# A change to a kernel

A Trainium2 kernel in raw Bass. Each change is traced through the code before it is run; then its result is given, and at the end why.

## The inputs

From the reference program:

~~~python
D_MODEL = 1024
BATCH = 1
SEQ = 1024
DEPTH = 1
N_META = 16
BLK = 128
WINDOW = 128
ROPE_THETA = 10000.0
EPS = 1e-6
NEG_INF = -1e30
SWA_HQ = 8
SWA_HKV = 2
SWA_G = SWA_HQ // SWA_HKV
SWA_DH = 64
DIFF_H = 8
DIFF_DQ = 32
DIFF_DV = 2 * DIFF_DQ
IN_WIDTHS = (SWA_HQ * SWA_DH, SWA_HKV * SWA_DH, SWA_HKV * SWA_DH,
             DIFF_H * 2 * DIFF_DQ, DIFF_H * 2 * DIFF_DQ, DIFF_H * DIFF_DV)
IN_WIDTH = 2304
MIX_WIDTH = SWA_HQ * SWA_DH + DIFF_H * DIFF_DV
N_EXPERTS = 32
TOP_K = 4
D_FF = D_MODEL
SWIGLU_LIMIT = 7.0
SWIGLU_ALPHA = 1.702
MOE_BLK = 128
kernel_name = "hymba_swa_sink_diffattn_gptoss_moe"
_drawn_inputs = setup_inputs
def setup_inputs(seed: int = 0) -> dict:
    key = jax.random.key(seed)
    ks = jax.random.split(key, 24)
    f32 = jnp.float32
    def nrm(k, shape, s):
        return jax.random.normal(k, shape, f32) * s
    def gain(k, shape):
        return 1.0 + 0.05 * jax.random.normal(k, shape, f32)
    return {
        "x": nrm(ks[0], (BATCH, SEQ, D_MODEL), 1.0),
        "meta_tokens": nrm(ks[1], (N_META, D_MODEL), 1.0),
        "g_attn": gain(ks[2], (DEPTH, D_MODEL)),
        "w_in": nrm(ks[3], (DEPTH, D_MODEL, IN_WIDTH), D_MODEL ** -0.5),
        "g_q_swa": gain(ks[4], (DEPTH, SWA_DH)),
        "g_k_swa": gain(ks[5], (DEPTH, SWA_DH)),
        "g_q_diff": gain(ks[6], (DEPTH, DIFF_DQ)),
        "g_k_diff": gain(ks[7], (DEPTH, DIFF_DQ)),
        "sink_swa": nrm(ks[8], (DEPTH, SWA_HQ), 0.5),
        "lambda_q1": nrm(ks[9], (DEPTH, DIFF_DQ), 0.1),
        "lambda_k1": nrm(ks[10], (DEPTH, DIFF_DQ), 0.1),
        "lambda_q2": nrm(ks[11], (DEPTH, DIFF_DQ), 0.1),
        "lambda_k2": nrm(ks[12], (DEPTH, DIFF_DQ), 0.1),
        "g_diff_head": gain(ks[13], (DEPTH, DIFF_DV)),
        "w_out": nrm(ks[14], (DEPTH, MIX_WIDTH, D_MODEL), MIX_WIDTH ** -0.5),
        "g_ffn": gain(ks[15], (DEPTH, D_MODEL)),
        "w_router": nrm(ks[16], (DEPTH, D_MODEL, N_EXPERTS), D_MODEL ** -0.5),
        "b_router": nrm(ks[17], (DEPTH, N_EXPERTS), 0.01),
        "w_mlp1": nrm(ks[18], (DEPTH, N_EXPERTS, D_MODEL, 2 * D_FF), D_MODEL ** -0.5),
        "b_mlp1": nrm(ks[19], (DEPTH, N_EXPERTS, 2 * D_FF), 0.02),
        "w_mlp2": nrm(ks[20], (DEPTH, N_EXPERTS, D_FF, D_MODEL), D_FF ** -0.5),
        "b_mlp2": nrm(ks[21], (DEPTH, N_EXPERTS, D_MODEL), 0.02),
    }
def setup_inputs(seed=0):
    import zlib
    import numpy as np
    out = dict(_drawn_inputs(seed))
    spreads = {}
    factors = {'g_q_swa': 5.522,
     'g_k_swa': 3.717,
     'sink_swa': 8.0,
     'lambda_q2': 3.492,
     'b_mlp1': 5.73,
     'b_mlp2': 6.584}
    for name, (base, spread) in spreads.items():
        noise = np.random.default_rng([zlib.crc32(name.encode()), seed]).standard_normal(out[name].shape)
        drawn = base * np.exp(spread * noise) if base else spread * noise
        out[name] = __import__('jax').numpy.asarray(drawn.astype(out[name].dtype))
    for name, factor in factors.items():
        out[name] = (out[name] * factor).astype(out[name].dtype)
    return out
~~~

## The kernel

This version passes the check below. Parts that the changes do not touch are left out, as marked.

~~~python
import math
from contextlib import ExitStack
import numpy as np
import concourse.bass as bass
from concourse import mybir
F32 = mybir.dt.float32
F32R = mybir.dt.float32r
I32 = mybir.dt.int32
U32 = mybir.dt.uint32
ALU = mybir.AluOpType
ACT = mybir.ActivationFunctionType
AX = mybir.AxisListType
P = 128
D = 1024
KC = D // P
SEQ = 1024
NT = SEQ // P
N_META = 16
KEYS = SEQ + N_META
EPS = 1e-6
EPS_HEAD = 1e-5
HQ, HKV, DH = 8, 2, 64
G = HQ // HKV
HD, DQ, DV = 8, 32, 64
LAMBDA_INIT = 0.8 - 0.6 * math.exp(0.0)
QA, KA, VA, QD, KD, VD, IN_W = 0, 512, 640, 768, 1280, 1792, 2304
R_KA, R_QD, R_KD, R_W = 512, 640, 1152, 1664
RC = R_W // P
N_EXP, TOP_K = 32, 4
# ... lines 30 to 32 left out
JOB = 2 * P
FEW = P // 2
MAX_JOBS = N_EXP + SEQ * TOP_K // JOB - 1
NJ = 64
NEG = -1e30
def chained(eng, sem):
    n = [0]
    def step(ins):
        n[0] += 1
        ins.then_inc(sem, 1)
        eng.wait_ge(sem, n[0])
    return step
# ... lines 45 to 51 stand in the diff
        def sem(n):
            used.append(nc.alloc_semaphore(n + "_in"))
# ... lines 54 to 78 stand in the diff
        table = sb("rope_gain", [P, 2, 2, T * DH])
        sq = sb("sq", [P, GW])
        qn = sb("qn", [P, 2, GW])
        t1 = sb("t1", [P, GW])
        t2 = sb("t2", [P, GW])
        ro = sb("ro", [P, 2, GW])
# ... lines 85 to 94 left out
        w_landed = [sem(f"w_landed{k}") for k in range(RAW)]
        w_hi, w_lo, w_used = sem("w_hi_split"), sem("w_lo_split"), sem("w_used")
        x_sem = [sem(f"x_landed{i}") for i in range(2)]
        first_landed, const_landed, consts_set = sem("first_landed"), sem("const_landed"), sem("consts_set")
        ss_done, std_done, rs_done, u_done = sem("ss_done"), sem("std_done"), sem("rs_done"), sem("u_done")
        ut_ps, uhi_done, ulo_done = sem("u_transposed"), sem("ut_hi_done"), sem("ut_lo_done")
        proj_ps, proj_out = sem("proj_ready"), sem("proj_copied")
        sq_done, hs_done, hstd_done = sem("head_squares"), sem("head_sums"), sem("head_std")
        qn_done, table_done, t1_done, t2_done, ro_done = (sem("qn_done"), sem("table_done"), sem("t1_done"),
# ... lines 104 to 111 stand in the diff
            w = 2 * DH if c0 == KA else c1 - c0
            return rows[t], w, d, gain, (0 if d == DH else 2 * 32)
        def rope_gain(i, part):
            r, w, d = heads(i)[0:3]
            g, t = items[i]
            return table[0:r, g % 2, part, t * d:(t + 1) * d].unsqueeze(1).broadcast_to((r, w // d, d))
# ... lines 118 to 121 left out
        def cols(i):
            t = items[i][1]
            return slice(t * P, t * P + rows[t])
# ... lines 125 to 131 left out
        block = ctx.enter_context(nc.Block())
        @block.sync
        def _(sp):
            def load_x(t):
                if t >= 2:
                    sp.wait_ge(u_done, t - 1)
                src = a["x"][0, t * P:(t + 1) * P, :] if t < NT else a["meta_tokens"][:, :]
                sp.dma_start(xs[0:rows[t], t % 2, :], src).then_inc(x_sem[t % 2], 16)
            def load_w(p):
                g, k = divmod(p, KC)
                c0, c1 = groups[g][0:2]
                if p >= RAW:
                    sp.wait_ge(w_lo, p - RAW + 1)
                sp.dma_start(raw[:, p % RAW, 0:c1 - c0], a["w_in"][0, k * P:(k + 1) * P, c0:c1]
                             ).then_inc(w_landed[p % RAW], 16)
            def store(i):
                h, (g, t) = i - FH, items[i]
                r, w = heads(i)[0:2]
                c = groups[g][2] // P
                sp.wait_ge(hi_done, h + 1)
                sp.wait_ge(lo_done, h + 1)
# ... lines 153 to 158 stand in the diff
            for p in range(RAW):
                load_w(p)
            load_x(1)
            for p in range(RAW, KC):
                load_w(p)
            sp.dma_start(rope[:, 0:NT, :], a["rope"][0:SEQ, :].rearrange("(t p) n -> p t n", p=P)
                         ).then_inc(const_landed, 16)
            sp.wait_ge(rope_set, 1)
            sp.dma_start(rope[0:N_META, NT, :], a["rope"][SEQ:KEYS, :]).then_inc(const_landed, 16)
            for i, n in enumerate(("g_q_swa", "g_k_swa")):
                sp.dma_start(gains[:, i, :], a[n][0, :].partition_broadcast(P)).then_inc(const_landed, 16)
            for i, n in enumerate(("g_q_diff", "g_k_diff")):
                sp.dma_start(gaind[:, i, :], a[n][0, :].partition_broadcast(P)).then_inc(const_landed, 16)
# ... lines 172 to 174 left out
            for m in range(NI + 4):
                if m + 3 < T:
                    load_x(m + 3)
                for p in late(m) if m < NI else ():
                    if p + RAW < NP:
# ... lines 180 to 187 stand in the diff
                r = rows[t]
                act.wait_ge(x_sem[t % 2], 16 * (t // 2 + 1))
                if t >= 1:
                    act.wait_ge(ut_ps, t)
                act.activation(us[0:r, :], xs[0:r, t % 2, :], ACT.Square, accum_out=ss[0:r, t:t + 1]).then_inc(ss_done, 1)
# ... lines 193 to 196 left out
            def high_w(p):
                w = groups[p // KC][1] - groups[p // KC][0]
                act.wait_ge(w_landed[p % RAW], 16 * (p // RAW + 1))
                g, k = divmod(p, KC)
                if k >= KC - LATE and g:
# ... lines 202 to 208 stand in the diff
                act.copy(ut_hi[:, :, t * P:t * P + r], ptu[:, :, :].rearrange("p b (c n) -> p (b c) n", n=P)[:, :, 0:r]
                         ).then_inc(uhi_done, 1)
            def evict(i):
                g, t = items[i]
                r, w = rows[t], groups[g][1] - groups[g][0]
                act.wait_ge(proj_ps, i + 1)
                if g == 0:
                    act.copy(v_all[0:r, t, 128:640], pp[0:r, i % 4, 0:512]).then_inc(proj_out, 1)
# ... lines 217 to 260 left out
        def _(dve):
# ... lines 262 to 264 left out
            def norm(t):
# ... lines 266 to 271 left out
                dve.scalar_tensor_tensor(out=us[0:r, :], in0=xs[0:r, t % 2, :], scalar=rs[0:r, t:t + 1],
                                         in1=g_sb[0:r, :], op0=ALU.mult, op1=ALU.mult).then_inc(u_done, 1)
# ... lines 274 to 280 stand in the diff
                dve.wait_ge(uhi_done, t + 1)
                n = slice(t * P, t * P + r)
                dve.tensor_tensor(ut_lo[:, :, n], ptu[:, :, :].rearrange("p b (c n) -> p (b c) n", n=P)[:, :, 0:r],
                                  ut_hi[:, :, n].bitcast(F32), ALU.subtract).then_inc(ulo_done, 1)
# ... lines 285 to 353 left out
        def _(pool):
# ... lines 355 to 357 left out
            def make_table(g):
                d, gain = groups[g][3:5]
# ... lines 360 to 383 left out
        def _(pe):
            def transpose_u(t):
# ... lines 386 to 391 left out
                ins.then_inc(ut_ps, 1)
            def transpose_qk(i):
# ... lines 394 to 398 left out
                for c in range(w // P):
                    ins = pe.transpose(ptq[:, h % 2, c * P:c * P + r], ro[0:r, h % 2, c * P:(c + 1) * P], ident[0:r, 0:r])
                ins.then_inc(qk_ps, 1)
            def products(i, k0, k1):
                g, t = items[i]
# ... lines 404 to 415 stand in the diff
                    ins.then_inc(proj_ps, 1)
            pe.wait_ge(first_landed, 16 * 2)
            transpose_u(0)
            for m in range(NI + 2):
                if m < NI:
                    g, t = items[m]
                    if g == 0:
                        pe.wait_ge(ulo_done, t + 1)
                    if m >= 4:
# ... lines 425 to 427 left out
                        else:
                            pe.wait_ge(qn_done, h + 1)
                            if items[m - 4][0] == NG - 1:
                                pe.wait_ge(proj_out, FH + m - 3 - first_of[NG - 1])
                    products(m, 0, KC // 2)
                    if g == 0 and t + 1 < T:
                        transpose_u(t + 1)
                    products(m, KC // 2, KC)
# ... lines 436 to 441 stand in the diff
        self.raw = ctx.enter_context(nc.sbuf_tensor("raw_first", [P, self.SLOTS, 2048], F32, side="right"))
        self.landed = [ctx.enter_context(nc.semaphore(f"w_landed{i}")) for i in range(self.SLOTS)]
    def w_out(self):
        return self.raw[:, :, :].rearrange("p s (k n) -> p (s k) n", n=D)
    def load(self, sp, a):
        w1 = a["w_mlp1"][0, 0].rearrange("(h k p) n -> h p k n", h=2, p=P)
        for k in range(self.SLOTS):
            n0 = (0, D)[k // 2]
            sp.dma_start(self.raw[:, k, :].rearrange("p (k n) -> p k n", n=512), w1[k % 2, :, :, n0:n0 + 512]
                         ).then_inc(self.landed[k], 16)
class BiasRows:
    HIGH, LOW = slice(N_EXP, 2 * N_EXP), slice(2 * N_EXP, 3 * N_EXP)
    def __init__(self, nc, ctx):
        sb = lambda n, s, d=F32: ctx.enter_context(nc.sbuf_tensor(n, s, d))
        self.ident = sb("ident5", [P, P])
        self.dense = sb("dense_gates", [P, NT, 3, N_EXP])
        self.b2_p = sb("b2_parts", [3 * N_EXP, D], F32R)
class RouteWeights:
    LOADS = 8
    def __init__(self, nc, ctx, first):
        sb = lambda n, s, d=F32: ctx.enter_context(nc.sbuf_tensor(n, s, d, side="right"))
        self.nc = nc
        self.first = first
        self.w_sb = first.w_out()
        self.wr = sb("w_router_sb", [P, KC, N_EXP])
        self.br = sb("b_router_sb", [P, N_EXP])
        self.gd = sb("g_head_sb", [P, DV])
        self.gf = sb("g_ffn_sb", [P, D])
        self.cst = sb("cst", [P, C_W])
        self.ones = sb("ones", [P, P])
        self.landed = ctx.enter_context(nc.semaphore("route_landed"))
    def load(self, sp, a):
        landed = self.landed
        sp.dma_start(self.cst[:, :], a["consts"][:, :]).then_inc(landed, 16)
        sp.dma_start(self.gd[:, :], a["g_diff_head"][0, :].partition_broadcast(P)).then_inc(landed, 16)
        for c in range(2):
            sp.dma_start(self.w_sb[:, 4 * c:4 * c + 4, :],
                         a["w_out"][0, 512 * c:512 * c + 512, :].rearrange("(k p) n -> p k n", p=P)).then_inc(landed, 16)
        sp.dma_start(self.gf[:, :], a["g_ffn"][0, :].partition_broadcast(P)).then_inc(landed, 16)
        sp.dma_start(self.br[:, :], a["b_router"][0, :].partition_broadcast(P)).then_inc(landed, 16)
        with self.nc.allow_non_contiguous_dma("128 byte rows, once"):
# ... lines 483 to 492 stand in the diff
        self.const_landed = sem("const_landed2")
        self.st_sem = [sem(f"stack_landed{i}") for i in range(2)]
    def load_small(self, sp, a):
        for i, n in enumerate(("lambda_q1", "lambda_k1", "lambda_q2", "lambda_k2")):
            sp.dma_start(self.lam[:, i, :], a[n][0, :].partition_broadcast(P)).then_inc(self.const_landed, 16)
# ... lines 498 to 507 stand in the diff
        ps = lambda n, s: ctx.enter_context(nc.psum_tensor(n, s, F32))
# ... lines 509 to 515 stand in the diff
        pt = sb("pt", [P, 2, 9, 512])
        ot = sb("ot", [DV, 512])
# ... lines 518 to 522 left out
        s_ps = [ps("s_ps0", [P, 2, 512]), ps("s_ps1", [P, 2, 512])]
        t_ps = ps("t_ps", [P, 2, 512])
        x_ps = ps("x_ps", [P, 512])
# ... lines 526 to 535 left out
        U = HD * NT
        NG = U // 4
        LAG = 7
        STEPS = U + LAG + 2
        block = ctx.enter_context(nc.Block())
# ... lines 541 to 551 left out
        def _(sp):
            weights.load(sp, a)
            for h in range(2, HD):
                sp.wait_ge(scores_ready, 2 * NT * (h - 1))
                stacks.load_head(sp, qk_dram, h)
        @block.scalar
        def _(act):
# ... lines 559 to 601 left out
        def _(dve):
# ... lines 603 to 619 left out
            def maximum(n, i):
                k, at = (2 * n + i) % 4, 2 * (n % NT) + i
# ... lines 622 to 666 left out
        def _(pool):
            pool.wait_ge(lam_done, 1)
            for n in range(U + 1):
                if n < U:
                    h, at = n // NT, 2 * (n % NT)
                    if n >= 2:
                        pool.wait_ge(combined, n - 1)
                    pool.wait_ge(x_copied, use_of[("scores", h)] + 1)
                    pool.tensor_copy(e[:, n % 2, :, SEQ:KEYS], meta_s[:, h % 2, at:at + 2, :]).then_inc(meta_in, 1)
                if n >= 1:
                    u = n - 1
                    pool.wait_ge(inverted, u + 1)
                    if u >= 2:
                        pool.wait_ge(combined, u - 1)
                    pool.tensor_scalar(ratio[:, u % 2:u % 2 + 1], total[:, u % 16, 0:1], inverse[:, u % 16, 1:2], lw[:, 5:6],
                                       ALU.mult, ALU.mult).then_inc(ratio_done, 1)
        @block.tensor
        def _(pe):
            def scores(n, i):
                h, t = n // NT, n % NT
# ... lines 687 to 693 stand in the diff
                if use_of[what] >= 1:
                    pe.wait_ge(x_copied, use_of[what])
            def meta_scores(h):
                pe.wait_ge(st_sem[h % 2], 16 * 8 * (h // 2 + 1))
                free_x(("scores", h))
# ... lines 699 to 705 stand in the diff
                pe.wait_ge(combined, u + 1)
                for g in range(2):
# ... lines 708 to 742 left out
            for n in range(STEPS):
# ... lines 744 to 751 left out
                    scores(n + 1, 0)
                if 2 <= n <= U + 1:
# ... lines 754 to 769 stand in the diff
        mx = sb("mx", [P, 2, G])
        nm = sb("nma", [P, 2, G])
        ls = sb("lsa", [P, 2, G])
        xs = sb("xsink", [P, 2, G])
        rl = sb("rla", [P, 4, G])
        s_ps = ps("sa_ps", [P, 4, 512])
        t_ps = ps("ta_ps", [P, 2, 512])
# ... lines 777 to 785 stand in the diff
        t_ready, t_copied = sem("ta_ready"), sem("ta_copied")
        o_ready, ot_done, ob_ready, ob_done = sem("oa_ready"), sem("ota_done"), sem("ob_ready"), sem("ob_done")
        dve_chain = sem("dve_chain3")
        U = NT * HKV
        bands = [[t + d for d in (-1, 0, 1) if 0 <= t + d < NT] for t in range(NT)]
        which = [0 if t == 0 else 2 if t == NT - 1 else 1 for t in range(NT)]
        nchunk = [len(bands[u // HKV]) + 1 for u in range(U)]
# ... lines 793 to 838 stand in the diff
                t, g = u // HKV, u % HKV
                pe.wait_ge(exp_done, G * (u + 1))
                for c in chunks:
                    n = before[u] + c
                    w = P if c < nchunk[u] - 1 else N_META
# ... lines 844 to 877 left out
        def copy_chunk(op, eng, u, c):
            n = before[u] + c
            w = P if c < nchunk[u] - 1 else N_META
            eng.wait_ge(t_ready, n + 1)
            if n >= 1:
                eng.wait_ge(t_copied, n)
            if u >= 2 and c < 2:
                eng.wait_ge(o_ready, u - 1)
            op(pt[0:w, u % 2, c, :], t_ps[0:w, n % 2, :]).then_inc(t_copied, 1)
# ... lines 887 to 901 stand in the diff
                    dve.tensor_scalar(nm[:, b, :], mx[:, b, :], -1.0, None, ALU.mult).then_inc(nm_done, 1)
                    dve.tensor_tensor(xs[:, b, :], sink[:, g * G:(g + 1) * G], mx[:, b, :], ALU.subtract).then_inc(sink_in, 1)
                if 1 <= n <= U:
                    u = n - 1
                    dve.wait_ge(sink_exp, u + 1)
                    dve.wait_ge(exp_done, G * (u + 1))
                    step(dve.tensor_tensor(ls[:, u % 2, :], ls[:, u % 2, :], xs[:, u % 2, :], ALU.add))
                    dve.reciprocal(rl[:, u % 4, :], ls[:, u % 2, :]).then_inc(rl_done, 1)
                    for c in range(2, nchunk[u]):
                        copy_chunk(dve.tensor_copy, dve, u, c)
                if n >= 3:
                    u = n - 3
                    t, g = u // HKV, u % HKV
                    dve.wait_ge(ob_ready, u + 1)
                    dve.wait_ge(rl_done, u + 1)
                    for j in range(G):
                        hcol = (g * G + j) * DH
                        ins = dve.tensor_scalar(mixed[:, t, hcol:hcol + DH], ob_ps[:, j * DV:(j + 1) * DV],
                                                rl[:, u % 4, j:j + 1], None, ALU.mult)
# ... lines 921 to 927 stand in the diff
                        copy_chunk(act.copy, act, n - 1, c)
                if n < U:
                    b, w = n % 2, width(n)
                    act.wait_ge(nm_done, n + 1)
                    if n >= 2:
                        act.wait_ge(rl_done, n - 1)
                    for j in range(G):
                        act.activation(sm[:, b, j, 0:w], sm[:, b, j, 0:w], ACT.Exp, bias=nm[:, b, j:j + 1],
                                       accum_out=ls[:, b, j:j + 1]).then_inc(exp_done, 1)
                    act.wait_ge(sink_in, n + 1)
                    act.activation(xs[:, b, :], xs[:, b, :], ACT.Exp).then_inc(sink_exp, 1)
                if n >= 2:
                    u = n - 2
                    act.wait_ge(o_ready, u + 1)
                    if u >= 2:
                        act.wait_ge(ob_ready, u - 1)
                    act.copy(ot[:, u % 2, :], o_ps[0:DV, :]).then_inc(ot_done, 1)
def route(nc, a, mixed, gates, picks, jobs, bias, sums, v_dram, slot_dram, weights):
    with ExitStack() as ctx:
        sb = lambda n, s, d=F32: ctx.enter_context(nc.sbuf_tensor(n, s, d))
        sem = lambda n: ctx.enter_context(nc.semaphore(n))
        ps = lambda n, s: ctx.enter_context(nc.psum_tensor(n, s, F32))
        w_sb, wr, br, gd, gf = weights.w_sb, weights.wr, weights.br, weights.gd, weights.gf
        cst, ones, landed = weights.cst, weights.ones, weights.landed
        xs = sb("xs4", [P, 2, D])
# ... lines 953 to 966 left out
        top = sb("top", [P, NT, 8])
# ... lines 968 to 973 left out
        dst = sb("dst", [P, NT, TOP_K])
# ... lines 975 to 1002 left out
        block = ctx.enter_context(nc.Block())
# ... lines 1004 to 1009 left out
        def _(sp):
            def load_x(t):
                if t >= 2:
                    sp.wait_ge(h2_done, 2 * (t - 1))
                sp.dma_start(xs[:, t % 2, :], a["x"][0, t * P:(t + 1) * P, :]).then_inc(x_sem[t % 2], 16)
            load_x(0)
            load_x(1)
            for i in range(3):
                sp.dma_start(b2[i * N_EXP:(i + 1) * N_EXP, :], a["b_mlp2"][0]).then_inc(b2_landed, 16)
            sp.dma_start(bias.ident[:, :], a["consts"][:, C_ID:C_ID + P]).then_inc(b2_landed, 16)
            for t in range(NT):
                sp.wait_ge(h2_done, 2 * (t + 1))
                sp.dma_start(sums[t * P:(t + 1) * P, :], h2[:, t % 2, :]).then_inc(h2_sem[t % 2], 16)
                if t + 2 < NT:
                    load_x(t + 2)
                if t == 1:
                    sp.wait_ge(wo_high, 8)
                    sp.wait_ge(wo_low, 8)
                    weights.first.load(sp, a)
                sp.wait_ge(v_done, t + 1)
                sp.dma_start(v_dram[t * P:(t + 1) * P, :], vs[:, t % 2, :]).then_inc(v_sem[t % 2], 16)
            for i in range(2):
                sp.wait_ge(h2_sem[i], 16 * (NT // 2))
                sp.wait_ge(v_sem[i], 16 * (NT // 2))
        @block.gpsimd
        def _(pool):
            pool.memset(none[:, :, 1], 0).then_inc(ready, 1)
            pool.iota(none[:, :, 0], pattern=[[1, JOB]], base=SEQ, channel_multiplier=0).then_inc(ready, 1)
            pool.iota(code[:, :, :, 0], pattern=[[P, NT], [0, TOP_K]], base=0, channel_multiplier=1).then_inc(codes_set, 1)
            pool.wait_ge(ready, 2)
            pool.dma_start(slot_dram.rearrange("(p n) c -> p (n c)", p=P), none[:, :, :].rearrange("p n c -> p (n c)")
                           ).then_inc(cleared, 16)
            pool.wait_ge(cleared, 16)
            pool.wait_ge(codes_set, 1)
            for t in range(NT):
                pool.wait_ge(dst_done, t + 1)
                for k in range(TOP_K):
                    pool.indirect_dma_start(out=slot_dram[:, :],
                                            out_offset=bass.IndirectOffsetOnAxis(ap=dsti[:, t, k:k + 1], axis=0),
                                            in_=code[:, t, k, :], in_offset=None).then_inc(scattered, 16)
            pool.wait_ge(scattered, 16 * NT * TOP_K)
        @block.scalar
        def _(act):
# ... lines 1053 to 1100 left out
        def _(dve):
# ... lines 1102 to 1222 left out
        def _(pe):
            ident = cst[:, C_ID:C_ID + P]
# ... lines 1225 to 1294 left out
def experts(nc, a, first, bias, jobs, v_dram, slot_dram, sums):
    with ExitStack() as ctx:
        sb = lambda n, s, d=F32: ctx.enter_context(nc.sbuf_tensor(n, s, d))
        sem = lambda n: ctx.enter_context(nc.semaphore(n))
        ps = lambda n, s: ctx.enter_context(nc.psum_tensor(n, s, F32))
        NP = 12
        RAW, SPL, AHEAD, OWN = 6, 4, 3, 3
        PK = KC // 2
        later = sb("raw_later", [P, RAW - first.SLOTS, PK * 512])
        whi = sb("whi", [P, SPL, PK * 512], F32R)
        wlo = sb("wlo", [P, SPL, PK * 512], F32R)
# ... lines 1306 to 1320 left out
        ident = bias.ident
        rows = sb("bias_rows", [P, OWN, 2, 512])
# ... lines 1323 to 1327 left out
        G, LIN = 0, 1
# ... lines 1329 to 1350 left out
        block = ctx.enter_context(nc.Block())
        w1 = a["w_mlp1"][0].rearrange("e (h k p) n -> e h p k n", h=2, p=P)
        w2 = a["w_mlp2"][0].rearrange("e (c k p) n -> e c p k n", c=4, p=P)
        L = bass.ds
# ... lines 1355 to 1484 left out
        def _(act):
# ... lines 1486 to 1521 left out
            def finish(j, half, kind):
# ... lines 1523 to 1529 left out
                for q in range(2):
                    src = y_ps[:, q, :] if half == 0 else gl_ps[:, q, 1, :]
# ... lines 1532 to 1584 left out
        def _(dve):
# ... lines 1586 to 1635 left out
            def keep_h(j, c, half, kind):
                dve.wait_ge(t_hi[half], j * 2 + (c + half + 1))
                src = cols4(t_ps[:, half, :])
# ... lines 1639 to 1724 left out
        def _(pe):
# ... lines 1726 to 1760 left out
            def first(j, k, half, few):
                part, c = (k // 2) % 2, k // 4
# ... lines 1763 to 1851 left out
def build(nc, a, out):
    dram = lambda n, s, d=F32: nc.dram_tensor(n, s, d, kind="Internal").ap()
    qk_dram = dram("qk_dram", [2, R_W, KEYS])
# ... lines 1855 to 1857 left out
    with nc.sbuf_tensor("gates", [P, NT, TOP_K], F32) as gates, nc.sbuf_tensor("jobs", [1, 4, NJ], I32) as jobs, \
            nc.sbuf_tensor("picks", [P, NT, TOP_K], F32) as picks, ExitStack() as whole:
        with ExitStack() as late:
# ... lines 1861 to 1873 stand in the diff
def rope_table():
    pos = np.concatenate([np.arange(N_META, KEYS), np.arange(N_META)]).astype(np.float32)
    cols = []
    for d in (DH, DQ):
# ... lines 1878 to 1916 left out
~~~

## The check

Each version is built for the chip and then run in the instruction-level simulator with its race detector on. The run must end, and the outputs must be finite and agree with the reference within bounds. A version can fail by a data race, a semaphore race, a deadlock, NaN or inf, wrong values, a read of memory that it has not written, or a refusal by the build. The simulator fills memory that was never written with NaN and refuses most reads of bytes that still belong to an earlier tile.

## Change 1, to the kernel above

~~~diff
--- before.py
+++ after.py
@@ -45,7 +45,7 @@
 def release(nc, semaphores):
     nc.clear_and_free_semaphores(semaphores)
     nc.all_engine_barrier()
-def project(nc, a, v_all, ident, qk_dram):
+def project(nc, a, v_all, ident, early_win, qk_dram):
     with ExitStack() as ctx:
         sb = lambda n, s, d=F32: ctx.enter_context(nc.sbuf_tensor(n, s, d))
         used = []
@@ -54,25 +54,28 @@
             return used[-1]
         T = NT + 1
         RAW, RING, GW = 4, 13, 512
+        LENT = early_win.SLOTS
         LATE = 2 * KC - RING
         groups = [(VD, VD + 512, None, 0, 0), (QD, QD + 512, R_QD, DQ, 0), (KD, KD + 512, R_KD, DQ, 1),
                   (QA, QA + 512, 0, DH, 0), (KA, KA + 256, R_KA, DH, 1)]
         NG = len(groups)
         rows = [P] * NT + [N_META]
-        items = [(g, t) for g in range(NG) for t in range(T) if t < NT or groups[g][0] not in (QD, QA)]
+        tiles = {QD: [*range(NT)], QA: [*range(NT)], KA: [NT, *range(NT)]}
+        items = [(g, t) for g in range(NG) for t in tiles.get(groups[g][0], range(T))]
         NI = len(items)
-        first_of = [items.index((g, 0)) for g in range(NG)]
+        first_of = [min(i for i in range(NI) if items[i][0] == g) for g in range(NG)]
         last_of = [max(i for i in range(NI) if items[i][0] == g) for g in range(NG)]
         FH = first_of[1]
+        early_win.stores = [32 * ((NI - FH + 1 - i) // 2) for i in range(2)]
         NP = NG * KC
         raw = sb("w_in_raw", [P, RAW, GW])
-        whi = sb("w_in_hi", [P, RING, GW], F32R)
-        wlo = sb("w_in_lo", [P, RING, GW], F32R)
+        whi_own = sb("w_in_hi", [P, RING - LENT, GW], F32R)
+        wlo_own = sb("w_in_lo", [P, RING - LENT, GW], F32R)
         xs = sb("xs", [P, 2, D])
+        g_sb = early_win.gain
         us = sb("us", [P, D])
         ut_hi = sb("ut_hi", [P, KC, KEYS], F32R)
         ut_lo = sb("ut_lo", [P, KC, KEYS], F32R)
-        g_sb = sb("g_attn_sb", [P, D])
         rope = sb("rope_sb", [P, NT + 1, 96])
         gains = sb("gains_sb", [P, 2, DH])
         gaind = sb("gaind_sb", [P, 2, DQ])
@@ -104,8 +107,14 @@
                                                          sem("t2_done"), sem("rotated"))
         qk_ps, hi_done, lo_done = sem("qk_transposed"), sem("hi_done"), sem("lo_done")
         rope_set = sem("rope_set")
-        qk_stored = [sem(f"qk_stored{i}") for i in range(2)]
+        qk_stored = early_win.stored
         dve_chain = sem("dve_chain1")
+        def ring(p):
+            s, n = p % RING, groups[p // KC][1] - groups[p // KC][0]
+            if 1 <= s <= LENT:
+                return early_win.k_slots[:, s - 1, 0:n], early_win.q_slots[:, s - 1, 0:n]
+            s = max(0, s - LENT)
+            return whi_own[:, s, 0:n], wlo_own[:, s, 0:n]
         def heads(i):
             g, t = items[i]
             c0, c1, at, d, gain = groups[g]
@@ -153,6 +162,23 @@
                 for part, buf in ((0, hi), (1, lo)):
                     dst = qk_dram[part].rearrange("(c p) n -> p c n", p=P)[:, c:c + w // P, t * P:t * P + r]
                     sp.dma_start(dst, buf[:, h % 2, 0:w // P, 0:r].bitcast(F32)).then_inc(qk_stored[h % 2], 16)
+            def await_stored(i):
+                h = i - FH
+                sp.wait_ge(qk_stored[h % 2], 32 * (h // 2 + 1))
+            def prefetch(r):
+                if r == -4:
+                    sp.wait_ge(u_done, T)
+                    early_win.load_mask(sp, a)
+                if r in (0, 1):
+                    sp.wait_ge(proj_ps, last_of[NG - 2] + 1)
+                    await_stored(items.index((NG - 2, 1)))
+                    early_win.load_queries(sp, qk_dram, r)
+                if r in (3, 4):
+                    await_stored(items.index((NG - 1, NT)))
+                    early_win.load_keys(sp, qk_dram, r - 3, SEQ, KEYS)
+                if r in (5, 6):
+                    await_stored(items.index((NG - 1, 2)))
+                    early_win.load_keys(sp, qk_dram, r - 5, 0, 3 * P)
             load_x(0)
             sp.dma_start(g_sb[:, :], a["g_attn"][0, :].partition_broadcast(P)).then_inc(first_landed, 16)
             sp.dma_start(ident[:, :], a["consts"][:, 0:P]).then_inc(first_landed, 16)
@@ -180,8 +206,7 @@
                         load_w(p + RAW)
                 if FH <= m - 3 < NI:
                     store(m - 3)
-            for i in range(2):
-                sp.wait_ge(qk_stored[i], 32 * ((NI - FH + 1 - i) // 2))
+                    prefetch(m - 3 - first_of[NG - 1])
         @block.scalar
         def _(act):
             def norm(t):
@@ -202,7 +227,7 @@
                     act.wait_ge(w_used, LATE * (g - 1) + k - (KC - LATE) + 1)
                 elif g >= 2:
                     act.wait_ge(proj_ps, last_of[g - 2] + 1)
-                act.copy(whi[:, p % RING, 0:w], raw[:, p % RAW, 0:w]).then_inc(w_hi, 1)
+                act.copy(ring(p)[0], raw[:, p % RAW, 0:w]).then_inc(w_hi, 1)
             def high_u(t):
                 r = rows[t]
                 act.wait_ge(ut_ps, t + 1)
@@ -274,7 +299,7 @@
             def low_w(p):
                 w = groups[p // KC][1] - groups[p // KC][0]
                 dve.wait_ge(w_hi, p + 1)
-                dve.tensor_tensor(wlo[:, p % RING, 0:w], raw[:, p % RAW, 0:w], whi[:, p % RING, 0:w].bitcast(F32), ALU.subtract
+                dve.tensor_tensor(ring(p)[1], raw[:, p % RAW, 0:w], ring(p)[0].bitcast(F32), ALU.subtract
                                   ).then_inc(w_lo, 1)
             def low_u(t):
                 r = rows[t]
@@ -404,12 +429,12 @@
                 r, w = rows[t], groups[g][1] - groups[g][0]
                 out = pp[0:r, i % 4, 0:w]
                 for k in range(k0, k1):
-                    s = (KC * g + k) % RING
+                    whi, wlo = ring(KC * g + k)
                     if i == first_of[g]:
                         pe.wait_ge(w_lo, KC * g + k + 1)
-                    pe.matmul(out, ut_hi[:, k, cols(i)], whi[:, s, 0:w], start=(k == 0), stop=False)
-                    pe.matmul(out, ut_hi[:, k, cols(i)], wlo[:, s, 0:w], start=False, stop=False)
-                    ins = pe.matmul(out, ut_lo[:, k, cols(i)], whi[:, s, 0:w], start=False, stop=(k == KC - 1))
+                    pe.matmul(out, ut_hi[:, k, cols(i)], whi, start=(k == 0), stop=False)
+                    pe.matmul(out, ut_hi[:, k, cols(i)], wlo, start=False, stop=False)
+                    ins = pe.matmul(out, ut_lo[:, k, cols(i)], whi, start=False, stop=(k == KC - 1))
                     if i == last_of[g] and k < LATE:
                         ins.then_inc(w_used, 1)
                 if k1 == KC:
@@ -436,6 +461,40 @@
                 if FH <= m - 2 < NI:
                     transpose_qk(m - 2)
 C_ID, C_TRI, C_EXP, C_BASE, C_JOB, C_STEP, C_W = 0, 128, 256, 288, 320, 384, 388
+class FirstWindow:
+    TILES, SLOTS = 2, 4
+    NK = (TILES + 1) * P
+    LOADS = 2 + 8
+    def __init__(self, nc, ctx):
+        sb = lambda n, s, d=F32: ctx.enter_context(nc.sbuf_tensor(n, s, d))
+        sem = lambda n: ctx.enter_context(nc.semaphore(n))
+        self.nc = nc
+        self.q_slots = sb("first_queries", [P, self.SLOTS, 512], F32R)
+        self.k_slots = sb("first_keys", [P, self.SLOTS, 512], F32R)
+        q, k = (b[:, :, :].rearrange("p s n -> p (s n)") for b in (self.q_slots, self.k_slots))
+        w = self.NK + N_META
+        self.q = q.rearrange("p (h n) -> p h n", h=HQ)
+        self.second_queries = q.rearrange("p (s n) -> p s n", n=SEQ)
+        self.k = k[:, 0:2 * HKV * w].rearrange("p (i h n) -> p i h n", i=2, h=HKV)
+        self.gain = sb("gain_mask_zero", [P, D])
+        self.mask = self.gain[:, 0:2 * P + N_META]
+        self.sink = sb("sink", [P, HQ])
+        self.landed = sem("first_window_landed")
+        self.mask_landed = sem("first_mask_landed")
+        self.stored = [sem(f"qk_stored{i}") for i in range(2)]
+    def load_mask(self, sp, a):
+        sp.dma_start(self.mask, a["masks"][:, 0, 0:2 * P + N_META]).then_inc(self.mask_landed, 16)
+        sp.dma_start(self.sink[:, :], a["sink_swa"][0, :].partition_broadcast(P)).then_inc(self.mask_landed, 16)
+    def load_queries(self, sp, qk_dram, part):
+        src = qk_dram[part, 0:HQ * DH, 0:self.TILES * P].rearrange("(h d) n -> d h n", d=DH)
+        sp.dma_start(self.q[64 * part:64 * part + 64, :, :].bitcast(F32), src).then_inc(self.landed, 16)
+    def load_keys(self, sp, qk_dram, part, n0, n1):
+        src = qk_dram[part, R_KA:R_KA + HKV * DH, n0:n1].rearrange("(h d) n -> d h n", d=DH)
+        at = n0 if n0 < SEQ else self.NK
+        for twice in range(2):
+            dst = self.k[64 * twice:64 * twice + 64, part, :, at:at + n1 - n0]
+            with self.nc.allow_non_contiguous_dma("64 byte rows of the meta keys, once"):
+                sp.dma_start(dst.bitcast(F32), src).then_inc(self.landed, 16)
 class FirstPieces:
     SLOTS = 4
     def __init__(self, nc, ctx):
@@ -483,10 +542,10 @@
             sp.dma_start(self.wr[:, :, :], a["w_router"][0].rearrange("(k p) n -> p k n", p=P)).then_inc(landed, 16)
         sp.dma_start(self.ones[:, :], a["ones"][:, :]).then_inc(landed, 16)
 class DiffStacks:
-    def __init__(self, nc, ctx, ident):
+    def __init__(self, nc, ctx, ident, early_win):
         sb = lambda n, s, d=F32: ctx.enter_context(nc.sbuf_tensor(n, s, d))
         sem = lambda n: ctx.enter_context(nc.semaphore(n))
-        self.q_st = sb("q_st", [P, 2, 2, SEQ], F32R)
+        self.q_st = [sb("q_st", [P, 2, SEQ], F32R), early_win.second_queries]
         self.k_st = sb("k_st", [P, 2, 2, KEYS], F32R)
         self.ident = ident
         self.lam = sb("lam", [P, 4, DQ])
@@ -498,10 +557,10 @@
     def load_head(self, sp, qk_dram, h):
         for j in range(4):
             rows = slice(32 * j, 32 * j + 32)
-            for buf, at, part, n in ((self.q_st, R_QD, j % 2, SEQ), (self.k_st, R_KD, j // 2, KEYS)):
+            for buf, at, part, n in ((self.q_st[h % 2], R_QD, j % 2, SEQ), (self.k_st[:, h % 2], R_KD, j // 2, KEYS)):
                 src = qk_dram[part, at + h * 64:at + h * 64 + 64, 0:n].rearrange("(s d) n -> d s n", s=2)
-                sp.dma_start(buf[rows, h % 2, :, 0:n].bitcast(F32), src).then_inc(self.st_sem[h % 2], 16)
-def attend_diff(nc, a, v_all, mixed, qk_dram, stacks, weights):
+                sp.dma_start(buf[rows, :, 0:n].bitcast(F32), src).then_inc(self.st_sem[h % 2], 16)
+def attend_diff(nc, a, v_all, mixed, qk_dram, early_win, stacks, weights):
     with ExitStack() as ctx:
         sb = lambda n, s, d=F32: ctx.enter_context(nc.sbuf_tensor(n, s, d))
         sem = lambda n: ctx.enter_context(nc.semaphore(n))
@@ -509,7 +568,7 @@
         q_st, k_st, ident, lam = stacks.q_st, stacks.k_st, stacks.ident, stacks.lam
         const_landed, st_sem = stacks.const_landed, stacks.st_sem
         e = sb("e", [P, 2, 2, KEYS])
-        zero = sb("zero", [P, SEQ])
+        zero = early_win.gain
         meta_s = sb("meta_s", [P, 2, 2 * NT, N_META])
         meta_nm = sb("meta_nm", [P, 2, 2 * NT])
         dsb = sb("dsb", [P, 2, KEYS])
@@ -687,7 +746,7 @@
                 if n >= 1:
                     pe.wait_ge(nm_ready, 2 * n + i - 1)
                 for c in range(2):
-                    ins = pe.matmul(s_ps[i][:, c, :], q_st[:, h % 2, i, t * P:(t + 1) * P],
+                    ins = pe.matmul(s_ps[i][:, c, :], q_st[h % 2][:, i, t * P:(t + 1) * P],
                                     k_st[:, h % 2, i, c * 512:(c + 1) * 512], start=True, stop=True)
                 ins.then_inc(scores_ready, 1)
             def free_x(what):
@@ -699,7 +758,7 @@
                 for t in range(NT):
                     for i in range(2):
                         k = 2 * t + i
-                        ins = pe.matmul(x_ps[:, k * N_META:(k + 1) * N_META], q_st[:, h % 2, i, t * P:(t + 1) * P],
+                        ins = pe.matmul(x_ps[:, k * N_META:(k + 1) * N_META], q_st[h % 2][:, i, t * P:(t + 1) * P],
                                         k_st[:, h % 2, i, SEQ:KEYS], start=True, stop=True)
                 ins.then_inc(x_ready, 1)
             def transposes(u):
@@ -754,16 +813,17 @@
                     transposes(n - 2)
                 if n + 1 < U:
                     scores(n + 1, 1)
-def attend_window(nc, a, v_all, ident, mixed, qk_dram, stacks):
+def attend_window(nc, a, v_all, ident, mixed, qk_dram, early_win, first, stacks):
     with ExitStack() as ctx:
         sb = lambda n, s, d=F32: ctx.enter_context(nc.sbuf_tensor(n, s, d))
         sem = lambda n: ctx.enter_context(nc.semaphore(n))
         ps = lambda n, s: ctx.enter_context(nc.psum_tensor(n, s, F32))
         BW = 3 * P + N_META
-        q_st = sb("qa_st", [P, HQ, SEQ], F32R)
-        k_st = sb("ka_st", [P, 2, HKV, KEYS], F32R)
-        masks = sb("masks", [P, 3, BW])
-        sink = sb("sink", [P, HQ])
+        Q0, K0 = early_win.TILES * P, (early_win.TILES - 1) * P
+        q_st = sb("qa_st", [P, HQ, SEQ - Q0], F32R)
+        k_st = sb("ka_st", [P, 2, HKV, SEQ - K0], F32R)
+        masks = first.raw[:, 0, 0:3 * BW].rearrange("p (i n) -> p i n", n=BW)
+        sink = early_win.sink
         sm = sb("sm", [P, 2, G, BW])
         pt = sb("pta", [P, 2, 4, 512])
         ot = sb("ota", [DV, 2, 512])
@@ -777,9 +837,8 @@
         o_ps = ps("oa_ps", [P, 512])
         ob_ps = ps("ob_ps", [P, 512])
         landed = sem("window_landed")
-        pieces = [((0, 2 * P), [(0, 3 * P), (SEQ, KEYS)]), ((2 * P, 4 * P), [(3 * P, 5 * P)]),
-                  ((4 * P, NT * P), [(5 * P, NT * P)])]
-        piece_landed = [sem(f"window_piece{i}") for i in range(3)]
+        pieces = [((Q0, 4 * P), (K0, 5 * P)), ((4 * P, NT * P), (5 * P, NT * P))]
+        piece_landed = [sem(f"window_piece{i}") for i in range(2)]
         s_ready, masked, mx_done, nm_done, exp_done = (sem("sa_ready"), sem("masked"), sem("maxa"), sem("nm_done"),
                                                        sem("expa_done"))
         sink_in, sink_exp, rl_done = sem("sink_in"), sem("sink_exp"), sem("rl_done")
@@ -793,46 +852,50 @@
         before = [sum(nchunk[:u]) for u in range(U + 1)]
         width = lambda u: P * (nchunk[u] - 1) + N_META
         block = ctx.enter_context(nc.Block())
-        def load_piece(eng, i, parts):
-            (q0, q1), cols = pieces[i]
-            for part in parts:
+        def load_piece(sp, i):
+            (q0, q1), (k0, k1) = pieces[i]
+            for part in range(2):
                 rows = slice(64 * part, 64 * part + 64)
                 src = qk_dram[part, 0:HQ * DH, q0:q1].rearrange("(h d) n -> d h n", d=DH)
-                eng.dma_start(q_st[rows, :, q0:q1].bitcast(F32), src).then_inc(piece_landed[i], 16)
+                sp.dma_start(q_st[rows, :, q0 - Q0:q1 - Q0].bitcast(F32), src).then_inc(piece_landed[i], 16)
+                src = qk_dram[part, R_KA:R_KA + HKV * DH, k0:k1].rearrange("(h d) n -> d h n", d=DH)
                 for twice in range(2):
-                    for k0, k1 in cols:
-                        src = qk_dram[part, R_KA:R_KA + HKV * DH, k0:k1].rearrange("(h d) n -> d h n", d=DH)
-                        dst = k_st[64 * twice:64 * twice + 64, part, :, k0:k1]
-                        with nc.allow_non_contiguous_dma("64 byte rows of the meta keys, once"):
-                            eng.dma_start(dst.bitcast(F32), src).then_inc(piece_landed[i], 16)
-        @block.gpsimd
-        def _(pool):
-            pool.dma_start(sink[:, :], a["sink_swa"][0, :].partition_broadcast(P)).then_inc(landed, 16)
-            pool.dma_start(masks[:, :, :], a["masks"][:, :, :]).then_inc(landed, 16)
+                    dst = k_st[64 * twice:64 * twice + 64, part, :, k0 - K0:k1 - K0]
+                    sp.dma_start(dst.bitcast(F32), src).then_inc(piece_landed[i], 16)
         @block.sync
         def _(sp):
-            load_piece(sp, 0, (0,))
-            load_piece(sp, 1, (0, 1))
-            load_piece(sp, 2, (0, 1))
+            sp.dma_start(masks[:, :, :], a["masks"][:, :, :]).then_inc(landed, 16)
+            for i in range(2):
+                sp.wait_ge(early_win.stored[i], early_win.stores[i])
+            load_piece(sp, 0)
+            load_piece(sp, 1)
             stacks.load_small(sp, a)
             for h in range(2):
+                if h == 1:
+                    sp.wait_ge(s_ready, G * HKV * early_win.TILES)
                 stacks.load_head(sp, qk_dram, h)
         @block.tensor
         def _(pe):
             def scores(u):
                 t, g = u // HKV, u % HKV
-                for i, ((q0, q1), cols) in enumerate(pieces):
-                    if g == 0 and t * P == q0:
-                        pe.wait_ge(piece_landed[i], 16 * (2 + 4 * len(cols)))
-                k0, nb = bands[t][0] * P, (nchunk[u] - 1) * P
+                for i, ((p0, p1), _) in enumerate(pieces):
+                    if g == 0 and t * P == p0:
+                        pe.wait_ge(piece_landed[i], 16 * 6)
+                nb = (nchunk[u] - 1) * P
+                if t < early_win.TILES:
+                    if u == 0:
+                        pe.wait_ge(early_win.landed, 16 * early_win.LOADS)
+                    qs, ks, q0, k0 = early_win.q, early_win.k, t * P, bands[t][0] * P
+                else:
+                    qs, ks, q0, k0 = q_st, k_st, t * P - Q0, bands[t][0] * P - K0
                 for j in range(G):
                     if u >= 1:
                         pe.wait_ge(masked, G * (u - 1) + j + 1)
-                    q = q_st[:, g * G + j, t * P:(t + 1) * P]
+                    q = qs[:, g * G + j, q0:q0 + P]
                     for part in range(2):
-                        pe.matmul(s_ps[:, j, 0:nb], q, k_st[:, part, g, k0:k0 + nb], start=(part == 0), stop=(part == 1))
+                        pe.matmul(s_ps[:, j, 0:nb], q, ks[:, part, g, k0:k0 + nb], start=(part == 0), stop=(part == 1))
                     for part in range(2):
-                        ins = pe.matmul(s_ps[:, j, nb:nb + N_META], q, k_st[:, part, g, SEQ:KEYS],
+                        ins = pe.matmul(s_ps[:, j, nb:nb + N_META], q, early_win.k[:, part, g, early_win.NK:early_win.NK + N_META],
                                         start=(part == 0), stop=(part == 1))
                     ins.then_inc(s_ready, 1)
             def weigh(u, chunks):
@@ -887,15 +950,18 @@
         @block.vector
         def _(dve):
             step = chained(dve, dve_chain)
-            dve.wait_ge(landed, 16 * 2)
+            dve.wait_ge(early_win.mask_landed, 16 * 2)
             for n in range(U + 3):
                 if n < U:
                     t, g, b, w = n // HKV, n % HKV, n % 2, width(n)
                     if n >= 2:
                         dve.wait_ge(t_ready, before[n - 1])
+                    if n == HKV:
+                        dve.wait_ge(landed, 16)
+                    mask = early_win.mask if t == 0 else masks[:, which[t], 0:w]
                     for j in range(G):
                         dve.wait_ge(s_ready, G * n + j + 1)
-                        dve.tensor_tensor_reduce(sm[:, b, j, 0:w], s_ps[:, j, 0:w], masks[:, which[t], 0:w], 1.0, NEG,
+                        dve.tensor_tensor_reduce(sm[:, b, j, 0:w], s_ps[:, j, 0:w], mask, 1.0, NEG,
                                                  ALU.add, ALU.max, mx[:, b, j:j + 1]).then_inc(masked, 1)
                     dve.wait_ge(masked, G * (n + 1))
                     step(dve.tensor_tensor(mx[:, b, :], mx[:, b, :], sink[:, g * G:(g + 1) * G], ALU.max))
@@ -921,7 +987,6 @@
                     ins.then_inc(ob_done, 1)
         @block.scalar
         def _(act):
-            load_piece(act, 0, (1,))
             for n in range(U + 2):
                 if 1 <= n <= U:
                     for c in range(2):
@@ -1861,13 +1926,14 @@
             with ExitStack() as early:
                 v_all = early.enter_context(nc.sbuf_tensor("v_all", [P, NT + 1, 640], F32))
                 ident = early.enter_context(nc.sbuf_tensor("ident", [P, P], F32))
-                project(nc, a, v_all, ident, qk_dram)
+                early_win = FirstWindow(nc, early)
+                project(nc, a, v_all, ident, early_win, qk_dram)
                 first = FirstPieces(nc, whole)
                 mixed = late.enter_context(nc.sbuf_tensor("mixed", [P, NT, D], F32, side="right"))
-                stacks = DiffStacks(nc, early, ident)
-                attend_window(nc, a, v_all, ident, mixed, qk_dram, stacks)
+                stacks = DiffStacks(nc, early, ident, early_win)
+                attend_window(nc, a, v_all, ident, mixed, qk_dram, early_win, first, stacks)
                 weights = RouteWeights(nc, late, first)
-                attend_diff(nc, a, v_all, mixed, qk_dram, stacks, weights)
+                attend_diff(nc, a, v_all, mixed, qk_dram, early_win, stacks, weights)
             bias = BiasRows(nc, whole)
             route(nc, a, mixed, gates, picks, jobs, bias, sums, v_dram, slot_dram, weights)
         experts(nc, a, first, bias, jobs, v_dram, slot_dram, sums)
~~~

### Trace

1. The diff, hunk by hunk.
 - `project` takes `early_win`. `LENT = 4`. Item order changes: group KA runs the meta tile first. `first_of` becomes a min. `stores` is computed.
 - `whi_own`/`wlo_own` hold 9 slots and `g_sb` becomes `early_win.gain`.
 - `qk_stored` comes from `early_win`, and `ring(p)` maps 13 slots.
 - `await_stored` and `prefetch` are new on sync. The final wait on `qk_stored` goes.
 - `act.copy`, `low_w` and `products` use `ring`.
 - `FirstWindow` is new: `first_queries`, `first_keys`, gain/mask/zero, `sink` and four semaphores.
 - `DiffStacks.q_st` becomes a list whose second entry lies on `first_queries`. `zero` is the gain tile.
 - `attend_window` has smaller `q_st`/`k_st`, masks in `first.raw` slot 0, two pieces, new waits, and no pool or ACT loads.
 - `build` passes the new objects.

2. Ring mapping. `if 1 <= s <= LENT` gives lent slots 0..3. Otherwise `max(0, s - LENT)` gives 0 for s=0 and 1..8 for s=5..12. Nine own slots plus four lent make 13 distinct places, so reuse distance stays 13 and the existing `w_used` and `proj_ps` waits still match. Each width n is at most 512. Closed.

3. Items. Groups have 9, 8, 9, 8, 9 tiles. `first_of` = 0, 9, 17, 26, 34; `last_of[3]` = 33; NI = 43; FH = 9. Item 34 is (4, 8) with 16 rows, items 35..42 are tiles 0..7. `products` waits `w_lo` at `i == first_of[g]`, so item 34 takes those waits. PE's `proj_out` wait counts positions, not tiles. Any test on `t == 0` would lie in the omitted lines; no verdict is drawn from them.

4. Are lent slots still in use when prefetched into? p with p % 13 in 1..4 are 1..4, 14..17 and 27..30. The last are group 3, k = 3..6. Group 4 is p = 32..39, slots 6..12 and 0. `sp.wait_ge(proj_ps, last_of[NG - 2] + 1)` waits for 34, after the last matmul of item 33. DVE's reads and writes of those slots precede `w_lo`, which PE waited for. Key loads come later on the same sequencer. Closed by that wait.

5. Is the gain tile free for the mask? `prefetch(-4)` runs at m-3 = 30 and waits `u_done` 9. The last visible reader, `scalar_tensor_tensor` in `norm(8)`, makes the ninth increment. Closed.

6. Are the DRAM rows stored before each prefetch? Three waits could in principle be met by later stores sharing a semaphore, which the Trainium skill's DMA page warns about.
 - r=0: item 27 has h=18, so `qk_stored[0]` ≥ 320. Stores through h=25 are issued. Store h waits `hi_done` and `lo_done`, whose writers must reuse `buf[:, h % 2]` from h-2; their guard is in omitted lines. If that guard waits for store h-2, as two-buffer reuse requires, h=17 and h=18 are complete.
 - r=3: item 34 has h=25, so sem 1 ≥ 416 = 32·13. Stores through h=28 are issued, and h=27 implies h=25 complete.
 - r=5: item 37 has h=28, so sem 0 ≥ 480 = 32·15. Stores through h=30 are issued; h=29 covers h=27. Tiles 0, 1, 2 are h=26, 27, 28.
 Later stores write other columns (384 upward), disjoint from 0:384. The two-buffer reuse carries the order, with the guard itself unprinted.

7. Counts. `load_queries` gives 2 DMAs. `load_keys` is called for r = 3, 4, 5, 6, two DMAs each, giving 8. `LOADS = 10`, and the PE wait of 160 matches. NI - FH = 34, so `stores` = 32·17 = 544 on both semaphores, and h = 0..33 has 17 of each parity. `mask_landed` gets 2 DMAs, waited as 32. Pieces: 2·(1+2) = 6, waited as 96.

8. The removed end-of-project wait: stores h=32 and 33 may still read `hi`/`lo` after those tiles are released. Does any early write land there? Bytes per partition: gates, jobs, picks 1280; `v_all` 23040; `ident` 512; lent 16384; gain 4096; `sink` 32; total 45344. Project adds raw 8192, own rings 36864, xs 8192, us 4096, ut 66560, rope 3456, gains 768, table 9216, sq 2048, qn 4096, t1 and t2 4096, ro 4096 = 151680. So what follows `ro`, where `hi`/`lo` would be declared (lines 85 to 94, omitted), starts near 197024.

9. With 208 KiB usable (the skill's SBUF page: 224 minus 16 scratch), the top is 212992. `raw_first` takes 180224..212992 and `mixed` 147456..180224. The masks view is slot 0: 4800 bytes, 180224..185024, which lies over `table`, `sq` and the start of `qn`. These are read by engines that finished before the block ended, not by store DMAs. Slots 2 and 3, from 196608 on, cover `hi`/`lo` and are first written by `weights.load` in the next block, after sync waited 544 on both. Left tiles of the window: 45344 + stacks 25344 + q 24576 + k 14336 + sm 12800 + pt 16384 + ot 4096 = 142880, plus small ones, below 147456. No early writer reaches the store sources. Closed by the layout.

10. Semaphore release: `qk_stored` is no longer in `used`, so the clear in `release` does not meet increments in flight. `first_window_landed` and `first_mask_landed` are also outside `used`. Closed.

11. Window indices. q: 8·256 = 2048, exactly the tile. k: 4·400 = 1600 ≤ 2048. u=0: k0=0, nb=256; t=1: nb=384 = NK; meta at 384..400. t=2: q0=0, k0 = 128-128 = 0, reads to local 384; piece 0 holds keys 128..640, local 0..512. t=3 reads local 128..512, inside. t=4 waits piece 1 at `t * P == p0` = 512. t=7: bands 6 and 7, local 640..896, the end of the tile. All written before read.

12. Masks. t=0 width is 2·128+16 = 272, equal to `early_win.mask`. At n = 2 DVE waits `landed` 16, one DMA. `which` for t ≥ 1 is 1 or 2. Matches.

13. Second head's queries overwrite `first_queries`. Sync waits `s_ready` = 4·2·2 = 16; u = 0..3 give 16 increments, each after the matmuls that read q. Later u use `q_st`; the meta keys live in `first_keys`, untouched. Can that wait stick? u = 2, 3 need masks, whose DMA sync issued first, and engine work that sync does not feed. No cycle.

14. `zero` on gain: same 1024 columns; its fill is in omitted lines of the next block, after DVE's mask reads have been consumed. The diff scores use `q_st[h % 2][:, i, ...]`, valid for handle and AP alike. Loads for h ≥ 2 still wait `scores_ready`.

15. Space in `attend_diff`: left 45344 + 25344 + e 16640 + meta_s 2048 + meta_nm 128 + dsb 8320 + pt 36864 + ot 2048 = 136736. Right: 65536 + wr 1024 + br 128 + gd 256 + gf 4096 + cst 1552 + ones 512 = 73104, leaving a limit of 139888. Free: 3152 bytes for lines 518 to 522, omitted. The named `total`, `inverse`, `ratio`, `lw` look like small statistics. Step 8's project total with 8192 for `hi`/`lo` is 205216, and growth there is only 32 bytes. The tightest point is not refuted by a printed line.

16. Weighing. No printed fault was found. The riskiest new access is the masks DMA into `raw_first` while stores may be in flight; the slot 0 address range closes it, and the 544 waits close the later slots. Remaining risk: the tight space in `attend_diff`, and omitted lines that might depend on tile order. The forecast is that the version passes.

Verdict before the run: it passes the check (chance of passing: 80 in 100).

### Result

The version passed the check. It also gave the right result on a Trainium2 chip.

## Why change 1 passed

A near version was refused by the build:

~~~text
AssertionError: ran out of SBUF while allocating tensor pt (dt.float32[128, 2, 9, 512]); need 36864B, have 34400B (base=121824, top=156224)
  line 1969, in kernel: build(nc, aps, out)
  line 1925, in build: attend_diff(nc, a, v_all, mixed, qk_dram, stacks, weights)
  line 566, in attend_diff: pt = sb("pt", [P, 2, 9, 512])
  line 556, in <lambda>: sb = lambda n, s, d=F32: ctx.enter_context(nc.sbuf_tensor(n, s, d))
~~~

From that version to this one (the hunks that bear on the fault; 10 others are left out):

~~~diff
--- before.py
+++ after.py
@@ -108,4 +110,10 @@
         qk_stored = early_win.stored
         dve_chain = sem("dve_chain1")
+        def ring(p):
+            s, n = p % RING, groups[p // KC][1] - groups[p // KC][0]
+            if 1 <= s <= LENT:
+                return early_win.k_slots[:, s - 1, 0:n], early_win.q_slots[:, s - 1, 0:n]
+            s = max(0, s - LENT)
+            return whi_own[:, s, 0:n], wlo_own[:, s, 0:n]
         def heads(i):
             g, t = items[i]
@@ -160,11 +168,10 @@
             def prefetch(r):
                 if r == -4:
+                    sp.wait_ge(u_done, T)
                     early_win.load_mask(sp, a)
-                if r == -3:
-                    sp.wait_ge(u_done, T)
-                    sp.wait_ge(ut_ps, T)
-                if r in (-3, -2):
+                if r in (0, 1):
+                    sp.wait_ge(proj_ps, last_of[NG - 2] + 1)
                     await_stored(items.index((NG - 2, 1)))
-                    early_win.load_queries(sp, qk_dram, r + 3)
+                    early_win.load_queries(sp, qk_dram, r)
                 if r in (3, 4):
                     await_stored(items.index((NG - 1, NT)))
@@ -463,17 +470,19 @@
         sem = lambda n: ctx.enter_context(nc.semaphore(n))
         self.nc = nc
-        self.q = sb("first_queries", [P, HQ, self.TILES * P], F32R)
-        self.k = sb("first_keys", [P, 2, HKV, self.NK + N_META], F32R)
-        self.mask = sb("first_mask", [P, 2 * P + N_META])
+        self.q_slots = sb("first_queries", [P, self.SLOTS, 512], F32R)
+        self.k_slots = sb("first_keys", [P, self.SLOTS, 512], F32R)
+        q, k = (b[:, :, :].rearrange("p s n -> p (s n)") for b in (self.q_slots, self.k_slots))
+        w = self.NK + N_META
+        self.q = q.rearrange("p (h n) -> p h n", h=HQ)
+        self.second_queries = q.rearrange("p (s n) -> p s n", n=SEQ)
+        self.k = k[:, 0:2 * HKV * w].rearrange("p (i h n) -> p i h n", i=2, h=HKV)
+        self.gain = sb("gain_mask_zero", [P, D])
+        self.mask = self.gain[:, 0:2 * P + N_META]
         self.sink = sb("sink", [P, HQ])
         self.landed = sem("first_window_landed")
         self.mask_landed = sem("first_mask_landed")
         self.stored = [sem(f"qk_stored{i}") for i in range(2)]
-    def rows_in(self):
-        return self.q[:, :, :].bitcast(F32).rearrange("p h n -> p (h n)").rearrange("p (i n) -> p i n", n=D)
-    def rows_scaled(self):
-        return self.k[:, :, :, :].bitcast(F32).rearrange("p i h n -> p (i h n)")[:, 0:D]
     def load_mask(self, sp, a):
-        sp.dma_start(self.mask[:, :], a["masks"][:, 0, 0:2 * P + N_META]).then_inc(self.mask_landed, 16)
+        sp.dma_start(self.mask, a["masks"][:, 0, 0:2 * P + N_META]).then_inc(self.mask_landed, 16)
         sp.dma_start(self.sink[:, :], a["sink_swa"][0, :].partition_broadcast(P)).then_inc(self.mask_landed, 16)
     def load_queries(self, sp, qk_dram, part):
@@ -534,8 +543,8 @@
         sp.dma_start(self.ones[:, :], a["ones"][:, :]).then_inc(landed, 16)
 class DiffStacks:
-    def __init__(self, nc, ctx, ident):
+    def __init__(self, nc, ctx, ident, early_win):
         sb = lambda n, s, d=F32: ctx.enter_context(nc.sbuf_tensor(n, s, d))
         sem = lambda n: ctx.enter_context(nc.semaphore(n))
-        self.q_st = sb("q_st", [P, 2, 2, SEQ], F32R)
+        self.q_st = [sb("q_st", [P, 2, SEQ], F32R), early_win.second_queries]
         self.k_st = sb("k_st", [P, 2, 2, KEYS], F32R)
         self.ident = ident
@@ -549,8 +558,8 @@
         for j in range(4):
             rows = slice(32 * j, 32 * j + 32)
-            for buf, at, part, n in ((self.q_st, R_QD, j % 2, SEQ), (self.k_st, R_KD, j // 2, KEYS)):
+            for buf, at, part, n in ((self.q_st[h % 2], R_QD, j % 2, SEQ), (self.k_st[:, h % 2], R_KD, j // 2, KEYS)):
                 src = qk_dram[part, at + h * 64:at + h * 64 + 64, 0:n].rearrange("(s d) n -> d s n", s=2)
-                sp.dma_start(buf[rows, h % 2, :, 0:n].bitcast(F32), src).then_inc(self.st_sem[h % 2], 16)
-def attend_diff(nc, a, v_all, mixed, qk_dram, stacks, weights):
+                sp.dma_start(buf[rows, :, 0:n].bitcast(F32), src).then_inc(self.st_sem[h % 2], 16)
+def attend_diff(nc, a, v_all, mixed, qk_dram, early_win, stacks, weights):
     with ExitStack() as ctx:
         sb = lambda n, s, d=F32: ctx.enter_context(nc.sbuf_tensor(n, s, d))
@@ -560,5 +569,5 @@
         const_landed, st_sem = stacks.const_landed, stacks.st_sem
         e = sb("e", [P, 2, 2, KEYS])
-        zero = sb("zero", [P, SEQ])
+        zero = early_win.gain
         meta_s = sb("meta_s", [P, 2, 2 * NT, N_META])
         meta_nm = sb("meta_nm", [P, 2, 2 * NT])
@@ -863,4 +872,6 @@
             stacks.load_small(sp, a)
             for h in range(2):
+                if h == 1:
+                    sp.wait_ge(s_ready, G * HKV * early_win.TILES)
                 stacks.load_head(sp, qk_dram, h)
         @block.tensor
~~~

The easiest place to break was SBUF room in `attend_diff`. The near version had a full `q_st` of `[P, 2, 2, SEQ]` (16384 bytes) beside a separate `first_queries`, `first_mask` and `zero`. Its message gives base 121824 and top 156224, so 34400 bytes were free and `pt` needed 36864, short by 2464.

This version puts the odd heads' queries on `early_win.second_queries`, which saves 8192, and uses `zero = early_win.gain`, which saves 4096. The larger key slots cost 1792, and the gain tile costs 3008 more than the mask it replaces. The net saving is 7488. By this count the base at `pt` is 114336, leaving 41888. The rule is the allocator's, from the message: a tensor must fit between base and top.

Sharing brings hazards of its own, and three of them are closed by a printed wait. `sp.wait_ge(proj_ps, last_of[NG - 2] + 1)` waits for 34 items, past the last use of lent slots by p = 27 to 30. `sp.wait_ge(u_done, T)` frees the gain tile for the mask. `sp.wait_ge(s_ready, G * HKV * early_win.TILES)` waits for 16, so head 1's queries overwrite only after units 0 to 3 have read the first ones. Removing those waits was not run.

The trace in hindsight. The forecast was right. Steps 4, 5 and 13 decided the shared tiles, and step 15 the space.

Step 9 is false in "the top is 212992" and "`raw_first` takes 180224..212992". The message's top 156224 plus 73104 bytes of right-side tiles reaches about 229376, so the 16384 bytes of scratch likely lie at the bottom. `raw_first` is then about 196608..229376. The left side shifts by nearly the same amount (the base at `pt` is 114336, against 97824 by the trace's sizes, a shift of 16512), so its overlap argument survives.

Step 15's "Free: 3152 bytes" should be 2976: base 114336 plus 36864 and 2048 is 153248, against 156224.

Step 6's "384 upward" holds for the key loads of columns 0:384 only. The next query store after h=18, item 28, writes columns 256 to 384, which is harmless because the query loads read only 0:256.

Step 6 rested on the unprinted `hi`/`lo` guard, step 8 on their place, steps 3 and 14 on left-out lines. The pass settles that lines 518 to 522 fit.

To carry over. When tiles are shared across phases to save SBUF, add up the tightest later phase in bytes against both allocation ends, then find for each shared tile the wait that puts its last old reader before its first new writer.
